# A change to a kernel

A Trainium2 kernel in raw Bass. Each change is traced through the code before it is run; then its result is given, and at the end why.

## The inputs

From the reference program:

~~~python
D_MODEL = 1024
BATCH = 1
SEQ = 1024
DEPTH = 1
CHUNK = 64
EPS = 1e-6
SSM_HEADS = 16
SSM_HEAD_DIM = 64
SSM_D_INNER = SSM_HEADS * SSM_HEAD_DIM
SSM_GROUPS = 2
SSM_STATE = 128
SSM_CONV = 4
SSM_XBC = SSM_D_INNER + 2 * SSM_GROUPS * SSM_STATE
GDN_HEADS = 8
GDN_DK = 128
GDN_DV = 128
GDN_KEY = GDN_HEADS * GDN_DK
GDN_VAL = GDN_HEADS * GDN_DV
GDN_CONV = 4
GDN_QKV = 2 * GDN_KEY + GDN_VAL
D_FF = 4 * D_MODEL
FFN_CONV = 3
PLE_DIM = 256
IN_SIZES = (SSM_D_INNER, SSM_XBC, SSM_HEADS, GDN_QKV, GDN_VAL, GDN_HEADS, GDN_HEADS, 2 * D_MODEL)
IN_SPLITS = tuple(sum(IN_SIZES[:j + 1]) for j in range(len(IN_SIZES) - 1))
D_IN = sum(IN_SIZES)
kernel_name = 'hybrid_ssd_deltanet_parallel_gated_block'
~~~

## The kernel

This version passes the check below. Parts that the changes do not touch are left out, as marked.

~~~python
import numpy as np
import concourse.bass as bass
from concourse import mybir
from concourse.alu_op_type import AluOpType as ALU
from contextlib import ExitStack
D_MODEL, SEQ = 1024, 1024
P = 128
KD = D_MODEL // P
NCH = SEQ // P
SSM_HEADS, SSM_HEAD_DIM, SSM_GROUPS = 16, 64, 2
HPG = SSM_HEADS // SSM_GROUPS
GDN_HEADS, GDN_DK = 8, 128
PLE_DIM = 256
D_FF = 4096
EPS = 1e-6
XBC_T, QKV_T, Z_T, GATE_T, MG_T = 12, 24, 8, 8, 16
# ... lines 17 to 24 left out
N_SPILL = 68
FFN_GROUPS = D_FF // (2 * P)
NBUF = 4
BIG = 1.0e30
TM_DT, TM_CUM, TM_EXP, TM_BETA, TM_WD, TM_LAST, N_TM = range(7)
N_LEVEL = 7
def hybrid_block_kernel(nc, x, p, g_mix_pre, w_in, conv_ssm_w, conv_ssm_b, ssm_dt_bias, ssm_a_log, ssm_d, ssm_norm_g,
# ... lines 32 to 40 left out
    x_cm = scratch("x_cm", [KD, P, SEQ])
    p_cm = scratch("p_cm", [2, P, SEQ])
    x1_cm = scratch("x1_cm", [KD, P, SEQ])
# ... lines 44 to 47 left out
    def sb(name, shape, dt=f32, c=None):
        return (c or ctx).enter_context(nc.sbuf_tensor(name, shape, dt))
    def sem(name):
        return ctx.enter_context(nc.semaphore(name))
    w_raw = sb("w_raw", [P, 2, 2048])
    w_hi = sb("w_hi", [P, 2, 1024], f32r)
    w_lo = sb("w_lo", [P, 2, 1024], f32r)
    ident = sb("ident", [P, P])
    ones = sb("ones", [P, P])
    eps_t = sb("eps_t", [P, 1])
# ... lines 58 to 68 left out
    def pcol(name, i=0):
        return par_f[:, PR[name] + i:PR[name] + i + 1]
    def pcol_at(name, i, it, per):
        return par_f[:, ds(it * per + (PR[name] + i), 1)]
    ps = ctx.enter_context(nc.psum_tensor("ps", [P, 8, 512], f32))
    def buf(b):
        return ps[:, 2 * b:2 * b + 2, :].rearrange("p a n -> p (a n)")
# ... lines 76 to 86 left out
    sub = ExitStack()
# ... lines 88 to 93 left out
    sub = ExitStack()
# ... lines 95 to 130 left out
    ph2.close()
    ph12.close()
    ph3 = ExitStack()
    act_hi3 = sb("act_hi3", [P, KD, SEQ], f32r, ph3)
    act_lo3 = sb("act_lo3", [P, KD, SEQ], f32r, ph3)
    tile3 = sb("tile3", [P, KD, SEQ], f32, ph3)
    ring3 = sb("ring3", [P, 2, SEQ], f32, ph3)
# ... lines 138 to 146 stand in the diff
    f_lo = sb("f_lo", [P, 2, 2, SEQ], f32r, sub)
    fa = sb("fa", [P, 2, SEQ], f32, sub)
    xin3 = sb("xin3", [P, SEQ + 4], f32, sub)
    sub.close()
# ... lines 151 to 159 stand in the diff
    p_rows = p.rearrange("l o (t q) d -> q (l o t) d", q=P)
    out_rows = out.rearrange("o (t q) d -> (o t) q d", q=P)
    w_in_k = w_in.rearrange("l (k q) n -> q (l k) n", q=P)
    spill_c = spill.rearrange("j q t -> q j t")
    def weights_k(w):
        return w.rearrange("l (k q) n -> q (l k) n", q=P)
# ... lines 166 to 175 left out
    unit_begun = sem("unit_begun")
    pool_met, dve_met = sem("pool_met"), sem("dve_met")
    split_done = sem("split_done")
    tile_done = [sem(f"tile_done{i}") for i in range(NBUF)]
    tile_free = [sem(f"tile_free{i}") for i in range(NBUF)]
    norm_sq = sem("norm_sq")
    norm_sum = sem("norm_sum")
    pads_done = sem("pads_done")
    norm_rs = sem("norm_rs")
    norm_h = sem("norm_h")
    hi_done = sem("hi_done")
    lo_done = sem("lo_done")
# ... lines 188 to 201 left out
        sem(n) for n in ("state_zero", "iota_done", "xd_ready", "xcd_ready", "inv_init", "s_ssm_dec", "s_gdn_dec"))
    xt_done, bt_done, vt_done, kt_done, nt_done, yt_done, ot_done = (
        sem(n) for n in ("xt_done", "bt_done", "vt_done", "kt_done", "nt_done", "yt_done", "ot_done"))
    sc_done, qk_sum, gram_mm, diag_done, off_done, st_done, yssq_done = (
        sem(n) for n in ("sc_done", "qk_sum", "gram_mm", "diag_done", "off_done", "st_done", "yssq_done"))
    prod_done, upd_mm, ks_done, qs_done, vn_done, o_done, ds_done = (
        sem(n) for n in ("prod_done", "upd_mm", "ks_done", "qs_done", "vn_done", "o_done", "ds_done"))
    qk_sq, qk_rs, dec_exp, b_copied, prod_copied, vn_copied, ysq_done, yrs_done, osq_done, orst_done = (
        sem(n) for n in ("qk_sq", "qk_rs", "dec_exp", "b_copied", "prod_copied", "vn_copied", "ysq_done", "yrs_done",
                         "osq_done", "orst_done"))
    cs_ready, x_scaled, v_scaled, qk_normed, k_scaled, m_ready, gram_done = (
        sem(n) for n in ("cs_ready", "x_scaled", "v_scaled", "qk_normed", "k_scaled", "m_ready", "gram_done"))
    mask_step, y_sum, s_ssm_new, y_mid, y_out, inv_step = (
        sem(n) for n in ("mask_step", "y_sum", "s_ssm_new", "y_mid", "y_out", "inv_step"))
    r_step, qs_scaled, s_gdn_new, o_sum, o_ssq, o_normed, yg_out = (
        sem(n) for n in ("r_step", "qs_scaled", "s_gdn_new", "o_sum", "o_ssq", "o_normed", "yg_out"))
    y_c = y_cm.rearrange("j q t -> q j t")
    N_CONST, N_PARAM_DMA = 15, 14
    def branch_weights(which, n):
        return weights_k((w_br_ssm, w_br_gdn)[which])[:, :, n * 256:(n + 1) * 256]
    y_in, mg_in, res_in, res4_in, out_kept = (
        [sem(f"{n}{i}") for i in range(2)] for n in ("y_in", "mg_in", "res_in", "res4_in", "out_kept"))
# ... lines 224 to 229 stand in the diff
    U_SMALL, U_PROJ = 0, 1
    O_PAR, O_X, O_P, O_NORM0, O_SMALL = 0, 1, 9, 11, 12
    O_XBC = 13
# ... lines 233 to 237 left out
    O_MG = O_GATE + GATE_T
    O_BRS = O_MG + MG_T
    U_BRS = 1 + N_SPILL
# ... lines 241 to 251 left out
    def uses(o0, n, it=None, per=0):
        c = (o0 + n) // NBUF
        return (o0 + n) % NBUF, c if it is None else it * (per // NBUF) + c
    def wait_tile(eng, o0, n=0, it=None, per=0):
        b, c = uses(o0, n, it, per)
        eng.wait_ge(tile_done[b], c + 1)
        return b
    def wait_buffer(eng, o0, n=0, it=None, per=0):
        b, c = uses(o0, n, it, per)
        if it is not None or c > 0:
            eng.wait_ge(tile_free[b], c)
        return b
    def raw_count(q0, n, it=None, per=0):
# ... lines 265 to 269 left out
    def load_block(eng, src, q0, n, it=None, per=0):
        slot, _ = raw_count(q0, n, it, per)
        if it is None:
            if q0 + n >= 2:
                eng.wait_ge(split_done, 4 * (q0 + n) - 6)
        else:
            eng.wait_ge(split_done, it * (4 * per) + (4 * (q0 + n) - 6))
        eng.dma_start(w_raw[:, slot, :].rearrange("p (k n) -> p k n", k=src.shape[1]), src).then_inc(raw_in[slot], 16)
    def split_unit(pool, u0, n, it=None, per=0, k=KD):
        u = u0 + n
        q = (u + 1) // 2
        slot, half = u % 2, (u + 1) % 2
        if u == 0:
            pool.wait_ge(small_in, 64)
            half = 0
# ... lines 285 to 300 left out
    def pe_unit(pe, u0, o0, n, it=None, per=0, mov=None, ready=None, per_o=None):
        mov_hi, mov_lo = mov
        u = u0 + n
        slot = u % 2
# ... lines 305 to 320 left out
    def pe_norm(pe, o, ring, nth):
        b = wait_buffer(pe, o)
        for k in range(KD):
            pe.wait_ge(norm_sq, KD * nth + k + 1)
            for half in range(2):
                last = nc.tensor.matmul(ps[:, 2 * b + half, :], ones[:, :], ring[:, k % 2, half * 512:half * 512 + 512],
                                        start=(k == 0), stop=(k == KD - 1))
            last.then_inc(norm_sum if k < KD - 1 else tile_done[b], 1)
    def act_norm_factor(act, o, rs, nth):
        b = wait_tile(act, o)
        nc.scalar.activation(rs[:, :], buf(b), ACT.Ln, scale=1.0 / D_MODEL, bias=eps_t[:, 0:1]).then_inc(tile_free[b], 1)
        act.wait_ge(tile_free[b], uses(o, 0)[1] + 1)
        nc.scalar.activation(rs[:, :], rs[:, :], ACT.Exp, scale=-0.5).then_inc(norm_rs, 1)
    def act_norm(act, o, src, ring, rs, nth, ready=None):
# ... lines 335 to 341 left out
    def dve_scale_split(dve, gname, src, ring, rs, hi, lo, nth, base):
        def low(k):
            dve.wait_ge(hi_done, base + k + 1)
            nc.vector.tensor_tensor(lo[:, k, :], ring[:, k % 2, :], hi[:, k, :].bitcast(f32), ALU.subtract).then_inc(lo_done, 1)
        dve.wait_ge(norm_rs, nth + 1)
        for k in range(KD):
            if k >= 2:
                dve.wait_ge(lo_done, base + k - 1)
            nc.vector.scalar_tensor_tensor(out=ring[:, k % 2, :], in0=src[:, k, :], scalar=pcol(gname, k), in1=rs[:, :],
                                           op0=ALU.mult, op1=ALU.mult).then_inc(norm_h, 1)
            if k >= 1:
                low(k - 1)
        low(KD - 1)
    HEAD_SP, HEAD_L, TM_SRC, TM_END = 14, 15, 2, 3
    def head_softplus(dve):
        v, step = nc.vector, [0]
# ... lines 358 to 722 left out
        v, step = nc.vector, [0]
# ... lines 724 to 737 left out
    def dve_mixer(dve):
# ... lines 739 to 757 left out
        with dve.Fori(0, NCH) as c:
# ... lines 759 to 824 left out
            for lv in range(1, N_LEVEL):
                for batch in range(2):
                    base = 4 * (lv - 1) + 2 * batch if lv < N_LEVEL - 1 else 4 * (lv - 1) + batch - 1
# ... lines 828 to 863 left out
            for batch in range(2):
# ... lines 865 to 867 left out
                v.tensor_tensor(s_gdn[:, h, :], hd(bank(batch), HA), s_gdn[:, h, :], ALU.add).then_inc(s_gdn_new, 1)
                after(dve, o_done, c * 2 + (batch + 1))
                v.tensor_tensor(qs[:, h, :], hd(bank(6 + batch), HA), qs[:, h, :], ALU.add).then_inc(o_sum, 1)
# ... lines 871 to 906 stand in the diff
    L_Y, L_MIX, L_FFN, L_X2 = KD, 3 * KD, 4 * KD, 5 * KD
    def sp_tail(sp):
        blocks = [2]
        def next_block():
            if blocks[0] < len(branch_blocks):
                load_block(sp, branch_blocks[blocks[0]], Q_BRS, blocks[0])
                blocks[0] += 1
        after(sp, ys_kept, 16 * NCH)
        after(sp, yg_kept, 16 * (NCH + 1))
        for which in range(2):
            for k in range(KD):
                i = which * KD + k
                if k >= 2 or which:
                    sp.wait_ge(lo_done, L_Y + i - 1)
                sp.dma_start(ring3[:, k % 2, :], y_cm[i][:, P * which:P * which + SEQ]).then_inc(y_in[k % 2], 16)
            for j in range(8):
                i = which * 8 + j
                if j % 2 == 0:
                    next_block()
# ... lines 926 to 987 stand in the diff
        wh, wl = (w[:, slot, :].rearrange("p (k n) -> p k n", k=2) for w in (w_hi, w_lo))
        for n in range(4):
            b = wait_buffer(pe, o, n, it, po)
            for k in range(2):
                for half in range(2):
                    dst = ps[:, 2 * b + half, :]
                    c = slice(half * 512, half * 512 + 512)
                    first = nc.tensor.matmul(dst, wh[:, k, n * P:(n + 1) * P], mov_hi[:, k, c], start=(k == 0), stop=False)
                    if n == 0 and k == 0 and half == 0:
                        first.then_inc(unit_begun, 1)
                    nc.tensor.matmul(dst, wh[:, k, n * P:(n + 1) * P], mov_lo[:, k, c], start=False, stop=False)
                    last = nc.tensor.matmul(dst, wl[:, k, n * P:(n + 1) * P], mov_hi[:, k, c], start=False, stop=(k == 1))
# ... lines 1000 to 1041 stand in the diff
            if which:
                b = wait_tile(act, O_BRG - 1)
            for k in range(KD):
                act.wait_ge(y_in[k % 2], 16 * (4 * which + k // 2 + 1))
                a(act_hi3[:, k, :], ring3[:, k % 2, :], ACT.Copy, scale=1.0 if which else pcol("ssm_norm_g", k)).then_inc(hi_done, 1)
        b = wait_tile(act, O_WO - 1)
# ... lines 1048 to 1069 stand in the diff
                t = 2 * g + i
                act.wait_ge(fconv, at_it(it, 12, 3 * t + 3))
                a(fa[:, i, :], fa[:, i, :], ACT.Gelu_apprx_tanh).then_inc(gelu_done, 1)
            for i in range(2):
                b, c = uses(o, 2 + i, it, PO)
                act.wait_ge(tile_free[b], c + 1)
# ... lines 1076 to 1132 stand in the diff
                hi = act_hi3[:, k, :].bitcast(f32)
                if which:
                    v.tensor_tensor(act_lo3[:, k, :], ring3[:, k % 2, :], hi, ALU.subtract).then_inc(lo_done, 1)
                else:
                    v.scalar_tensor_tensor(out=act_lo3[:, k, :], in0=ring3[:, k % 2, :], scalar=pcol("ssm_norm_g", k), in1=hi,
                                           op0=ALU.mult, op1=ALU.subtract).then_inc(lo_done, 1)
            for j in range(8):
                b = wait_tile(dve, (O_BRS, O_BRG)[which], j)
# ... lines 1141 to 1146 left out
                else:
                    if j >= 2:
                        dve.wait_ge(mixed, KD + j - 1)
                    v.tensor_tensor(sq3[:, j % 2, :], buf(b), mg3[:, j % 2, :], ALU.mult).then_inc(tile_free[b], 1)
                    dve.wait_ge(tile_free[b], uses(O_BRG, j)[1] + 1)
                    nc.vector.sem_inc(gated, 1)
                    v.tensor_tensor(tile3[:, j, :], tile3[:, j, :], sq3[:, j % 2, :], ALU.add).then_inc(mixed, 1)
# ... lines 1154 to 1165 stand in the diff
        def gu(it, g, u, q, o):
            for i in range(2):
                t = 2 * g + i
                def col_of(name, n):
                    return pcol(name, n) if it is None else pcol_at(name, n, it, 4)
                b = wait_tile(dve, o, i, it, PO)
                if it is not None or t > 0:
# ... lines 1173 to 1181 left out
            for i in range(2):
# ... lines 1183 to 1185 left out
                if it is not None or g > 0:
                    dve.wait_ge(f_lo_done, at_it(it, 4, t - 1))
                v.tensor_tensor(ring3[:, i, :], buf(b), fa[:, i, :], ALU.mult).then_inc(tile_free[b], 1)
            for i in range(2):
                t = 2 * g + i
                dve.wait_ge(f_hi_done, at_it(it, 4, t + 1))
                v.tensor_tensor(f_lo[:, g % 2, i, :], ring3[:, i, :], f_hi[:, g % 2, i, :].bitcast(f32), ALU.subtract).then_inc(f_lo_done, 1)
        def dn(it, g, u, q, o):
# ... lines 1194 to 1243 stand in the diff
            if t >= 2:
                b, c = uses(O_X, t - 2)
                sp.wait_ge(tile_done[b], c + 1)
            sp.dma_start(xrow[:, t % 2, :], x_rows[t]).then_inc(x_in[t % 2], 16)
# ... lines 1248 to 1254 left out
        for kind, col, tiles, j0, o0 in PROJ:
            def load(it, n):
                if n % 2 == 0:
                    c0 = col + P * n
                    src = w_in_k[:, :, c0:c0 + 2 * P] if it is None else w_in_k[:, :, ds(it * (4 * P) + c0, 2 * P)]
# ... lines 1260 to 1264 left out
    def _(pool):
# ... lines 1266 to 1275 left out
        for m, op, base, fill in ((ident, ALU.not_equal, 0, 1.0), (tri, ALU.is_ge, 0, 0.0), (m_incl, ALU.is_ge, 0, -BIG),
                                  (m_strict, ALU.is_gt, 0, -BIG)):
# ... lines 1278 to 1281 left out
        for kind, col, tiles, j0, o0 in PROJ:
# ... lines 1283 to 1286 left out
    def _(pe):
# ... lines 1288 to 1306 left out
        mov = (act_hi, act_lo)
        pe_unit(pe, U_SMALL, O_SMALL, 0, mov=mov, ready=(lo_done, 0))
        for kind, col, tiles, j0, o0 in PROJ:
# ... lines 1310 to 1351 left out
        for half in range(2):
            v = ssm_d.rearrange("o (k two) -> two (o k)", two=2)[half:half + 1, :]
            act.dma_start(d_ch[64 * half:64 * half + 64, :], v.broadcast_to([64, KD]), allow_slow_non_contiguous=True).then_inc(params_in, 16)
        for row, n, bias, a_log in ((ROW_DT, SSM_HEADS, ssm_dt_bias, ssm_a_log), (ROW_A, GDN_HEADS, gdn_dt_bias, gdn_a_log),
                                    (ROW_U, GDN_HEADS, gdn_dt_bias, gdn_a_log)):
# ... lines 1357 to 1389 left out
        for kind, col, tiles, j0, o0 in PROJ:
# ... lines 1391 to 1439 left out
        for kind, col, tiles, j0, o0 in PROJ:
# ... lines 1441 to 1490 left out
~~~

## The check

Each version is built for the chip and then run in the instruction-level simulator with its race detector on. The run must end, and the outputs must be finite and agree with the reference within bounds. A version can fail by a data race, a semaphore race, a deadlock, NaN or inf, wrong values, a read of memory that it has not written, or a refusal by the build. The simulator fills memory that was never written with NaN and refuses most reads of bytes that still belong to an earlier tile.

## Change 1, to the kernel above

~~~diff
--- before.py
+++ after.py
@@ -138,9 +138,9 @@
     sub = ExitStack()
     mg3 = sb("mg3", [P, 2, SEQ], f32, sub)
     sq3 = sb("sq3", [P, 2, SEQ], f32, sub)
-    res3 = sb("res3", [P, 2, SEQ], f32, sub)
+    res3 = sb("res3", [P, KD, SEQ], f32, sub)
     rs3 = sb("rs3", [P, SEQ], f32, sub)
-    acc3 = sb("acc3", [P, SEQ], f32, sub)
+    acc3 = sb("acc3", [P, 2, SEQ], f32, sub)
     sub.close()
     sub = ExitStack()
     f_hi = sb("f_hi", [P, 2, 2, SEQ], f32r, sub)
@@ -151,9 +151,15 @@
     sub = ExitStack()
     pj = sb("pj", [P, KD, SEQ], f32, sub)
     fa_again = sb("fa_again", [P, 2, SEQ], f32, sub)
-    p_hi4 = sb("p_hi4", [P, 2, SEQ], f32r, sub)
-    p_lo4 = sb("p_lo4", [P, 2, SEQ], f32r, sub)
+    rs4 = sb("rs4", [P, SEQ], f32, sub)
     res4 = sb("res4", [P, 2, SEQ], f32, sub)
+    sub_p = ExitStack()
+    p_hi4 = sb("p_hi4", [P, 2, SEQ], f32r, sub_p)
+    p_lo4 = sb("p_lo4", [P, 2, SEQ], f32r, sub_p)
+    sub_p.close()
+    sub_p = ExitStack()
+    out_st = sb("out_st", [P, 2, SEQ], f32, sub_p)
+    sub_p.close()
     sub.close()
     ph3.close()
     x_rows = x.rearrange("o (t q) d -> (o t) q d", q=P)
@@ -224,6 +230,7 @@
     p4_in, x1_kept = sem("p4_in"), sem("x1_kept")
     gated, mixed, acc_done, x1_step, x2_step, e_done, fin_step = (
         sem(n) for n in ("gated", "mixed", "acc_done", "x1_step", "x2_step", "e_done", "fin_step"))
+    late_sum, late_ln = sem("late_sum"), sem("late_ln")
     sq_done, gelu_done, f_hi_done, p_hi_done, fconv, f_lo_done, p_lo_done = (
         sem(n) for n in ("sq_done", "gelu_done", "f_hi_done", "p_hi_done", "fconv", "f_lo_done", "p_lo_done"))
     block = ctx.enter_context(nc.Block())
@@ -871,36 +878,64 @@
         out_sums(NCH)
         out_scale(NCH)
         out_gate(NCH)
-    U_BRG, U_WO, U_FFN = U_BRS + 8, U_BRS + 16, U_BRS + 24
+    HALF = SEQ // 2
+    U_BRG, U_WO, U_F0 = U_BRS + 8, U_BRS + 16, U_BRS + 32
+    U_F1 = U_F0 + 8
     Q_BRS = 1 + N_SPILL // 2
-    Q_FFN = Q_BRS + 12
+    Q_F0 = Q_BRS + 16
+    Q_F1 = Q_F0 + 4
     O_BRG, O_WO = O_BRS + 8, O_BRS + 16
-    O_N1 = O_WO + 8
-    O_N2 = O_N1 + 1
-    O_FFN = O_N2 + 1
+    O_WO_PAIR = [[O_WO + i for i in (0, 1, 2, 3)], [O_WO + i for i in (4, 6, 7, 9)]]
+    O_N1, O_N2 = O_WO + 5, O_WO + 8
+    O_F0 = O_WO + 10
+    O_F1 = O_F0 + 4
     FFN_ITERS = (FFN_GROUPS - 2) // 2
     GU_U, DN_U, GU_Q, DN_Q, GU_O, DN_O = 4, 2, 2, 1, 4, 8
-    U_LOOP, Q_LOOP, O_LOOP = U_FFN + 2 * GU_U + DN_U, Q_FFN + 2 * GU_Q + DN_Q, O_FFN + 2 * GU_O + DN_O
+    U_LOOP, Q_LOOP, O_LOOP = U_F1 + GU_U + DN_U, Q_F1 + GU_Q + DN_Q, O_F1 + GU_O + DN_O
     PU, PQ, PO = 2 * (GU_U + DN_U), 2 * (GU_Q + DN_Q), 2 * (GU_O + DN_O)
     U_LAST, Q_LAST, O_LAST = U_LOOP + FFN_ITERS * PU, Q_LOOP + FFN_ITERS * PQ, O_LOOP + FFN_ITERS * PO
-    O_N3 = O_LAST + DN_O
-    U_PP, Q_PP, O_PP = U_LAST + DN_U, Q_LAST + DN_Q, O_N3 + 1
-    U_PG, Q_PG, O_PG = U_PP + 2, Q_PP + 1, O_PP + 8
-    O_N4 = O_PG + 8
-    O_OUT = O_N4 + 1
+    O_LAST_PAIR = [[O_LAST + i for i in (0, 1, 2, 3)], [O_LAST + i for i in (4, 5, 7, 8)]]
+    U_PP, Q_PP, O_PP = U_LAST + DN_U, Q_LAST + DN_Q, O_LAST + 9
+    O_PP_TILE = [O_PP + i for i in (0, 1, 3, 4, 5, 6, 7, 8)]
+    O_N3 = [O_LAST + 6, O_PP + 2]
+    U_PG, Q_PG, O_PG = U_PP + 2, Q_PP + 1, O_PP + 9
+    O_PG_PAIR = [[O_PG + i for i in (0, 1, 2, 3)], [O_PG + i for i in (4, 6, 7, 12)]]
+    O_N4 = [O_PG + 5, O_PG + 13]
+    O_OUT = [O_PG + i for i in (8, 9, 10, 11, 14, 15, 16, 17)]
     def at_it(it, per, const):
         return const if it is None else it * per + const
-    def ffn_steps(eng, gate_up, down):
-        gate_up(None, 0, U_FFN, Q_FFN, O_FFN)
-        gate_up(None, 1, U_FFN + GU_U, Q_FFN + GU_Q, O_FFN + GU_O)
-        down(None, 0, U_FFN + 2 * GU_U, Q_FFN + 2 * GU_Q, O_FFN + 2 * GU_O)
+    def in_half(h):
+        return slice(h * HALF, h * HALF + HALF)
+    def pair_of(t, h, m):
+        return t[:, 2 * m:2 * m + 2, in_half(h)]
+    def by_two(ap):
+        return ap.rearrange("p (a n) -> p a n", a=2)
+    SQUARES = [("n1", 0, 0), ("n1", 0, 1), ("n1", 0, 2), ("n1", 0, 3), ("n1", 1, 0), ("n1", 1, 1),
+               ("n2", 0, 0), ("n2", 0, 1), ("n2", 0, 2), ("n2", 0, 3), ("n1", 1, 2), ("n1", 1, 3),
+               ("n2", 1, 0), ("n2", 1, 1), ("n2", 1, 2), ("n2", 1, 3)] + \
+        [(name, h, m) for name in ("n3", "n4") for h in range(2) for m in range(4)]
+    ADDED = [s for s in SQUARES if s[2]]
+    RS_COUNT = {("n1", 0): 2, ("n2", 0): 3, ("n1", 1): 4, ("n2", 1): 5, ("n3", 0): 6, ("n3", 1): 7, ("n4", 0): 8, ("n4", 1): 9}
+    STEP = {"S0": 1, "S1": 2, "S2": 3, "S3": 4, "A0": 5, "S4": 6, "S5": 7, "A1": 8, "S6": 9, "S7": 10, "A2": 11, "A3": 12}
+    def acc_of(name, h):
+        return {"n1": mg3, "n2": acc3, "n3": fa, "n4": fa}[name][:, h, :]
+    def squares_of(name):
+        return sq3 if name in ("n1", "n2") else ring3
+    def rs_of(name, h):
+        return (rs3 if name in ("n1", "n2") else rs4)[:, in_half(h)]
+    def adds_before(name, h):
+        return ADDED.index((name, h, 3)) + 1
+    def ffn_steps(eng, first, gate_up, down):
+        first()
+        gate_up(None, 1, U_F1, Q_F1, O_F1)
+        down(None, 0, U_F1 + GU_U, Q_F1 + GU_Q, O_F1 + GU_O)
         with eng.Fori(0, FFN_ITERS) as it:
             for i in range(2):
                 u, q, o = U_LOOP + i * PU // 2, Q_LOOP + i * PQ // 2, O_LOOP + i * PO // 2
                 gate_up(it, 2 + i, u, q, o)
                 down(it, 1 + i, u + GU_U, q + GU_Q, o + GU_O)
-    branch_blocks = [branch_weights(w, n) for w in range(2) for n in range(4)] + \
-        [weights_k(w_out)[:, :, n * 256:(n + 1) * 256] for n in range(4)]
+    wo_blocks = [weights_k(w_out)[:, :, n * 256:(n + 1) * 256] for n in range(4)]
+    branch_blocks = [branch_weights(w, n) for w in range(2) for n in range(4)] + wo_blocks + wo_blocks
     w_gate_k, w_up_k, w_pg_k = weights_k(w_ffn_gate), weights_k(w_ffn_up), weights_k(w_ple_gate)
     w_down_k = w_ffn_down.rearrange("l (g k q) n -> g q (l k) n", k=2, q=P)
     w_pp_k = weights_k(w_ple_proj)
@@ -926,62 +961,86 @@
                 if i >= 2:
                     sp.wait_ge(gated, i - 1)
                 sp.dma_start(mg3[:, j % 2, :], spill[J_MG + i]).then_inc(mg_in[j % 2], 16)
+        sp.dma_start(res3[:, :, :], x_cm.rearrange("k q t -> q k t")).then_inc(res_in[0], 16)
         while blocks[0] < len(branch_blocks):
             next_block()
+        def first_load():
+            for n in range(4):
+                load_block(sp, (w_gate_k, w_up_k)[n % 2][:, :, 0:256], Q_F0, n)
         def gu_load(it, g, u, q, o):
             for i, w in enumerate((w_gate_k, w_up_k)):
                 c0 = 256 * g
                 src = w[:, :, c0:c0 + 256] if it is None else w[:, :, ds(it * 512 + c0, 256)]
                 load_block(sp, src, q, i, it, PQ)
-            if it is None and g == 0:
-                for k in range(KD):
-                    if k >= 2:
-                        sp.wait_ge(x1_step, 2 * (k - 1))
-                    sp.dma_start(res3[:, k % 2, :], x_cm[k]).then_inc(res_in[k % 2], 16)
         def dn_load(it, g, u, q, o):
             src = w_down_k[g] if it is None else w_down_k[ds(it * 2 + g, 1)].rearrange("g q k n -> (g q) k n")
             load_block(sp, src, q, 0, it, PQ)
-        ffn_steps(sp, gu_load, dn_load)
+        ffn_steps(sp, first_load, gu_load, dn_load)
         sp.dma_start(res4[:, :, :], p_cm.rearrange("k q t -> q k t")).then_inc(p4_in, 16)
         dn_load(None, FFN_GROUPS - 1, U_LAST, Q_LAST, O_LAST)
         load_block(sp, w_pp_k, Q_PP, 0)
-        for k in range(KD):
-            sp.wait_ge(p_lo_done, 2)
-            sp.wait_ge(x1_kept, 16)
-            if k >= 2:
-                sp.wait_ge(x2_step, 2 * (k - 1))
-            sp.dma_start(res4[:, k % 2, :], x1_cm[k]).then_inc(res4_in[k % 2], 16)
-        for n in range(4):
-            load_block(sp, w_pg_k[:, :, n * 256:(n + 1) * 256], Q_PG, n)
+        load_block(sp, w_pg_k[:, :, 0:256], Q_PG, 0)
+        def x1_load(h, m):
+            i = 4 * h + m
+            if i < 2:
+                sp.wait_ge(p_lo_done, 2)
+                sp.wait_ge(x1_kept, 32)
+            else:
+                sp.wait_ge(x2_step, 12 * ((i - 2) // 4) + STEP[f"A{(i - 2) % 4}"])
+            sp.dma_start(by_two(res4[:, i % 2, :]), x1_cm[2 * m:2 * m + 2, :, in_half(h)].rearrange("k q t -> q k t")
+                         ).then_inc(res4_in[i % 2], 16)
+        x1_load(0, 0)
+        x1_load(0, 1)
+        load_block(sp, w_pg_k[:, :, 256:512], Q_PG, 1)
+        for i in range(2, 8):
+            x1_load(i // 4, i % 4)
+        for n in range(2, 8):
+            load_block(sp, w_pg_k[:, :, (n % 4) * 256:(n % 4 + 1) * 256], Q_PG, n)
         for t in range(NCH):
-            b, c = uses(O_OUT, t)
+            b, c = uses(O_OUT[t], 0)
             sp.wait_ge(tile_free[b], c + 1)
-            sp.dma_start(out_rows[t], ring3[:, t % 2, :]).then_inc(out_kept[t % 2], 16)
+            sp.dma_start(out_rows[t], out_st[:, t % 2, :]).then_inc(out_kept[t % 2], 16)
         for i in range(2):
             sp.wait_ge(out_kept[i], 16 * (NCH // 2))
         sp.wait_ge(xt_kept, 16)
         sp.wait_ge(pt_kept, 16)
     def pool_tail(pool):
-        for n in range(1, 24):
+        for n in range(1, 32):
             split_unit(pool, U_BRS, n)
+        def first_split():
+            for n in range(8):
+                split_unit(pool, U_F0, n)
         def gu_split(it, g, u, q, o):
             for n in range(GU_U):
                 split_unit(pool, u, n, it, PU)
         def dn_split(it, g, u, q, o):
             for n in range(DN_U):
                 split_unit(pool, u, n, it, PU, k=2)
-        ffn_steps(pool, gu_split, dn_split)
+        ffn_steps(pool, first_split, gu_split, dn_split)
         dn_split(None, FFN_GROUPS - 1, U_LAST, Q_LAST, O_LAST)
         for n in range(2):
             split_unit(pool, U_PP, n, k=2)
-        for n in range(8):
+        for n in range(16):
             split_unit(pool, U_PG, n)
-    def pe_sum(pe, o, acc, nth):
-        b = wait_buffer(pe, o)
-        pe.wait_ge(acc_done, KD * (nth + 1))
-        for half in range(2):
-            last = nc.tensor.matmul(ps[:, 2 * b + half, :], ones[:, :], acc[:, half * 512:half * 512 + 512], start=True, stop=True)
-        last.then_inc(tile_done[b], 1)
+    def pe_half(pe, u, dst, half, mov, lo_from=None):
+        slot = u % 2
+        pe.wait_ge(split_done, 2 * u + 2)
+        for k in range(KD):
+            if lo_from is not None:
+                pe.wait_ge(lo_done, lo_from(k))
+            wh, wl = (w[:, slot, k * P:(k + 1) * P] for w in (w_hi, w_lo))
+            first = nc.tensor.matmul(dst, wh, mov[0][:, k, in_half(half)], start=(k == 0), stop=False)
+            if k == 0:
+                first.then_inc(unit_begun, 1)
+            nc.tensor.matmul(dst, wh, mov[1][:, k, in_half(half)], start=False, stop=False)
+            last = nc.tensor.matmul(dst, wl, mov[0][:, k, in_half(half)], start=False, stop=(k == KD - 1))
+        return last
+    def pe_sum(pe, dst, name, h):
+        pe.wait_ge(acc_done, adds_before(name, h))
+        acc = acc_of(name, h)
+        for i in range(2):
+            last = nc.tensor.matmul(dst, ones[:, :], acc[:, in_half(i)], start=(i == 0), stop=(i == 1))
+        return last
     def pe_short(pe, u, o, it, pu, po, mov_hi, mov_lo):
         slot = u % 2
         pe.wait_ge(split_done, at_it(it, 2 * pu, 2 * u + 2))
@@ -1000,42 +1059,142 @@
             last.then_inc(tile_done[b], 1)
     def pe_tail(pe):
         mov = (act_hi3, act_lo3)
-        for u0, o0, base in ((U_BRS, O_BRS, L_Y), (U_BRG, O_BRG, L_Y + KD), (U_WO, O_WO, L_MIX)):
+        for u0, o0, base in ((U_BRS, O_BRS, L_Y), (U_BRG, O_BRG, L_Y + KD)):
             with pe.Fori(0, 2) as it:
                 for n in range(4):
                     pe_unit(pe, u0, o0, n, it, 4, mov=mov, ready=(lo_done, base) if n == 0 else None)
-        pe_sum(pe, O_N1, acc3, 0)
-        pe_norm(pe, O_N2, sq3, 1)
+        def lone_sum(o, name, h):
+            b = wait_buffer(pe, o)
+            pe_sum(pe, ps[:, 2 * b, :], name, h).then_inc(tile_done[b], 1)
+        def wo_pair(h, m):
+            b = wait_buffer(pe, O_WO_PAIR[h][m])
+            for i in range(2):
+                last = pe_half(pe, U_WO + 8 * h + 2 * m + i, ps[:, 2 * b + i, :], h, mov,
+                               (lambda k: L_MIX + k + 1) if h + m + i == 0 else None)
+            last.then_inc(tile_done[b], 1)
+        for m in range(4):
+            wo_pair(0, m)
+        wo_pair(1, 0)
+        lone_sum(O_N1, "n1", 0)
+        wo_pair(1, 1)
+        wo_pair(1, 2)
+        lone_sum(O_N2, "n2", 0)
+        wo_pair(1, 3)
+        def first_gu():
+            bufs = [wait_buffer(pe, O_F0, n) for n in range(4)]
+            for n in range(4):
+                pe_half(pe, U_F0 + n, ps[:, 2 * bufs[n], :], 0, mov, (lambda k: L_FFN + k // 2 + 1) if n == 0 else None)
+                if n == 0:
+                    pe_sum(pe, ps[:, 2 * bufs[3] + 1, :], "n1", 1).then_inc(late_sum, 1)
+            pe_sum(pe, ps[:, 2 * bufs[2] + 1, :], "n2", 1).then_inc(late_sum, 1)
+            for n in range(4):
+                if n >= 2:
+                    pe.wait_ge(late_ln, 4 - n)
+                if n == 2:
+                    pe.wait_ge(late_ln, 2)
+                last = pe_half(pe, U_F0 + 4 + n, ps[:, 2 * bufs[n] + 1, :], 1, mov,
+                               (lambda k: L_FFN + 4 + k // 2 + 1) if n == 0 else None)
+                last.then_inc(tile_done[bufs[n]], 1)
         def gu(it, g, u, q, o):
             for n in range(GU_U):
-                first = it is None and g == 0 and n == 0
-                pe_unit(pe, u, o, n, it, PU, mov=mov, ready=(lo_done, L_FFN) if first else None, per_o=PO)
+                pe_unit(pe, u, o, n, it, PU, mov=mov, per_o=PO)
         def dn(it, g, u, q, o):
             pe.wait_ge(f_lo_done, at_it(it, 4, 2 * g + 2))
             for n in range(DN_U):
                 pe_short(pe, u + n, o + 4 * n, it, PU, PO, f_hi[:, g % 2], f_lo[:, g % 2])
-        ffn_steps(pe, gu, dn)
-        dn(None, FFN_GROUPS - 1, U_LAST, Q_LAST, O_LAST)
-        pe_sum(pe, O_N3, fa[:, 0, :], 1)
+        ffn_steps(pe, first_gu, gu, dn)
+        def last_dn_pair(h, m):
+            g = FFN_GROUPS - 1
+            u = U_LAST + m // 2
+            b = wait_buffer(pe, O_LAST_PAIR[h][m])
+            pe.wait_ge(split_done, 2 * u + 2)
+            wh, wl = (w[:, u % 2, :].rearrange("p (k n) -> p k n", k=2) for w in (w_hi, w_lo))
+            fh, fl = f_hi[:, g % 2], f_lo[:, g % 2]
+            for i in range(2):
+                dst = ps[:, 2 * b + i, :]
+                c = slice((2 * m + i) % 4 * P, (2 * m + i) % 4 * P + P)
+                for k in range(2):
+                    first = nc.tensor.matmul(dst, wh[:, k, c], fh[:, k, in_half(h)], start=(k == 0), stop=False)
+                    if h == 0 and m == 0 and i == 0 and k == 0:
+                        first.then_inc(unit_begun, 1)
+                    mid = nc.tensor.matmul(dst, wh[:, k, c], fl[:, k, in_half(h)], start=False, stop=False)
+                    last = nc.tensor.matmul(dst, wl[:, k, c], fh[:, k, in_half(h)], start=False, stop=(k == 1))
+            last.then_inc(tile_done[b], 1)
+        pe.wait_ge(f_lo_done, D_FF // P)
+        for m in range(4):
+            last_dn_pair(0, m)
+        last_dn_pair(1, 0)
+        last_dn_pair(1, 1)
+        pe.wait_ge(tile_done[uses(O_LAST_PAIR[1][1], 0)[0]], uses(O_LAST_PAIR[1][1], 0)[1] + 1)
+        pe.sem_inc(unit_begun, 1)
+        lone_sum(O_N3[0], "n3", 0)
+        last_dn_pair(1, 2)
+        last_dn_pair(1, 3)
         pe.wait_ge(p_lo_done, 2)
-        for n in range(2):
-            pe_short(pe, U_PP + n, O_PP + 4 * n, None, 0, 0, p_hi4, p_lo4)
-        with pe.Fori(0, 2) as it:
-            for n in range(4):
-                pe_unit(pe, U_PG, O_PG, n, it, 4, mov=mov, ready=(lo_done, L_X2) if n == 0 else None)
-        pe_sum(pe, O_N4, fa[:, 0, :], 2)
-        pe.wait_ge(fin_step, 2 * KD)
-        for t in range(NCH):
-            b = wait_buffer(pe, O_OUT, t)
-            for k in range(KD):
-                last = nc.tensor.transpose(buf(b)[:, k * P:(k + 1) * P], pj[:, k, t * P:(t + 1) * P], ident[:, :])
+        for j in range(8):
+            u = U_PP + j // 4
+            b = wait_buffer(pe, O_PP_TILE[j])
+            pe.wait_ge(split_done, 2 * u + 2)
+            wh, wl = (w[:, u % 2, :].rearrange("p (k n) -> p k n", k=2) for w in (w_hi, w_lo))
+            c = slice(j % 4 * P, j % 4 * P + P)
+            for k in range(2):
+                for half in range(2):
+                    dst = ps[:, 2 * b + half, :]
+                    first = nc.tensor.matmul(dst, wh[:, k, c], p_hi4[:, k, in_half(half)], start=(k == 0), stop=False)
+                    if j % 4 == 0 and k == 0 and half == 0:
+                        first.then_inc(unit_begun, 1)
+                    nc.tensor.matmul(dst, wh[:, k, c], p_lo4[:, k, in_half(half)], start=False, stop=False)
+                    last = nc.tensor.matmul(dst, wl[:, k, c], p_hi4[:, k, in_half(half)], start=False, stop=(k == 1))
             last.then_inc(tile_done[b], 1)
-    def act_square(act, nth, j, src, ring):
-        if j >= 2:
-            act.wait_ge(acc_done, KD * nth + j - 1)
-        nc.scalar.activation(ring[:, j % 2, :], src, ACT.Square).then_inc(sq_done, 1)
+            if j == 1:
+                lone_sum(O_N3[1], "n3", 1)
+        def pg_pair(h, m):
+            b = wait_buffer(pe, O_PG_PAIR[h][m])
+            for i in range(2):
+                last = pe_half(pe, U_PG + 8 * h + 2 * m + i, ps[:, 2 * b + i, :], h, mov,
+                               (lambda k: L_X2 + 4 * h + k // 2 + 1) if m + i == 0 else None)
+            last.then_inc(tile_done[b], 1)
+        def out_transposes(h):
+            pe.wait_ge(fin_step, 12 * (h + 1))
+            for t in range(4 * h, 4 * h + 4):
+                b = wait_buffer(pe, O_OUT[t])
+                for k in range(KD):
+                    last = nc.tensor.transpose(buf(b)[:, k * P:(k + 1) * P], pj[:, k, t * P:(t + 1) * P], ident[:, :])
+                last.then_inc(tile_done[b], 1)
+        for m in range(4):
+            pg_pair(0, m)
+        pg_pair(1, 0)
+        lone_sum(O_N4[0], "n4", 0)
+        pg_pair(1, 1)
+        pg_pair(1, 2)
+        out_transposes(0)
+        pg_pair(1, 3)
+        lone_sum(O_N4[1], "n4", 1)
+        out_transposes(1)
     def act_tail(act):
         a = nc.scalar.activation
+        def square(name, h, m, src):
+            if m == 0:
+                dst = acc_of(name, h)
+            else:
+                i = ADDED.index((name, h, m))
+                if i >= 2:
+                    act.wait_ge(acc_done, i - 1)
+                dst = squares_of(name)[:, i % 2, :]
+            a(by_two(dst), src, ACT.Square).then_inc(sq_done, 1)
+        def factor(name, h, o):
+            b = wait_tile(act, o)
+            rs = rs_of(name, h)
+            a(rs, ps[:, 2 * b, :], ACT.Ln, scale=1.0 / D_MODEL, bias=eps_t[:, 0:1]).then_inc(tile_free[b], 1)
+            act.wait_ge(tile_free[b], uses(o, 0)[1] + 1)
+            a(rs, rs, ACT.Exp, scale=-0.5).then_inc(norm_rs, 1)
+        def late_factor(name, nth):
+            b, _ = uses(O_F0, 3 - nth)
+            rs = rs_of(name, 1)
+            act.wait_ge(late_sum, nth + 1)
+            a(rs, ps[:, 2 * b + 1, :], ACT.Ln, scale=1.0 / D_MODEL, bias=eps_t[:, 0:1]).then_inc(late_ln, 1)
+            act.wait_ge(late_ln, nth + 1)
+            a(rs, rs, ACT.Exp, scale=-0.5).then_inc(norm_rs, 1)
         after(act, ys_kept, 16 * NCH)
         after(act, yg_kept, 16 * (NCH + 1))
         for which in range(2):
@@ -1048,22 +1207,36 @@
         for k in range(KD):
             act.wait_ge(mixed, KD + k + 1)
             a(act_hi3[:, k, :], tile3[:, k, :], ACT.Copy).then_inc(hi_done, 1)
-        for j in range(8):
-            b = wait_tile(act, O_WO, j)
-            act.wait_ge(lo_done, L_MIX + KD)
-            act_square(act, 0, j, buf(b), sq3)
-            a(tile3[:, j, :], buf(b), ACT.Copy).then_inc(tile_free[b], 1)
-        act_norm_factor(act, O_N1, rs3, 1)
-        for k in range(KD):
-            if k >= 2:
-                act.wait_ge(norm_sum, KD - 1 + k - 1)
-            act.wait_ge(x1_step, 2 * k + 2)
-            a(sq3[:, k % 2, :], tile3[:, k, :], ACT.Square).then_inc(norm_sq, 1)
-        act.dma_start(x1_cm.rearrange("k q t -> q k t"), tile3[:, :, :]).then_inc(x1_kept, 16)
-        act_norm_factor(act, O_N2, rs3, 2)
-        for k in range(KD):
-            act.wait_ge(norm_h, KD + k + 1)
-            a(act_hi3[:, k, :], ring3[:, k % 2, :], ACT.Copy).then_inc(hi_done, 1)
+        def wo_out(h, m):
+            o = O_WO_PAIR[h][m]
+            b = wait_tile(act, o)
+            if h + m == 0:
+                act.wait_ge(lo_done, L_MIX + KD)
+            square("n1", h, m, by_two(buf(b)))
+            a(pair_of(tile3, h, m), by_two(buf(b)), ACT.Copy).then_inc(tile_free[b], 1)
+        def x1_squares(h):
+            for m in range(4):
+                act.wait_ge(x1_step, 12 * h + STEP[f"A{m}"])
+                square("n2", h, m, pair_of(tile3, h, m))
+            act.dma_start(x1_cm[:, :, in_half(h)].rearrange("k q t -> q k t"), tile3[:, :, in_half(h)]).then_inc(x1_kept, 16)
+        def h_highs(h):
+            for m in range(4):
+                act.wait_ge(norm_h, KD + 8 * h + 2 * m + 2)
+                a(pair_of(act_hi3, h, m), by_two(ring3[:, m % 2, :]), ACT.Copy).then_inc(hi_done, 1)
+        for m in range(4):
+            wo_out(0, m)
+        wo_out(1, 0)
+        factor("n1", 0, O_N1)
+        wo_out(1, 1)
+        x1_squares(0)
+        wo_out(1, 2)
+        factor("n2", 0, O_N2)
+        h_highs(0)
+        wo_out(1, 3)
+        late_factor("n1", 0)
+        x1_squares(1)
+        late_factor("n2", 1)
+        h_highs(1)
         act.wait_ge(lo_done, L_FFN + KD)
         def gu(it, g, u, q, o):
             for i in range(2):
@@ -1076,57 +1249,88 @@
                 if it is not None or g >= 2:
                     wait_tile(act, o - 1, 0, it, PO)
                 a(f_hi[:, g % 2, i, :], ring3[:, i, :], ACT.Copy).then_inc(f_hi_done, 1)
-        ffn_steps(act, gu, lambda *_: None)
+        ffn_steps(act, lambda: gu(None, 0, U_F0, Q_F0, O_F0), gu, lambda *_: None)
         act.wait_ge(p4_in, 16)
         for k in range(2):
             a(p_hi4[:, k, :], res4[:, k, :], ACT.Copy).then_inc(p_hi_done, 1)
         act.wait_ge(f_lo_done, D_FF // P)
-        for j in range(8):
-            b, c = uses(O_LAST, j)
+        def dn_square(h, m):
+            b, c = uses(O_LAST_PAIR[h][m], 0)
             act.wait_ge(tile_free[b], c + 1)
-            act_square(act, 1, j, tile3[:, j, :], ring3)
-        act_norm_factor(act, O_N3, fa[:, 1, :], 3)
-        for k in range(KD):
-            b = wait_tile(act, O_PP, k)
-            a(pj[:, k, :], buf(b), ACT.Copy).then_inc(tile_free[b], 1)
-            act.wait_ge(x2_step, 2 * k + 2)
-            a(act_hi3[:, k, :], tile3[:, k, :], ACT.Copy).then_inc(hi_done, 1)
-        for j in range(8):
-            if j >= 2:
-                act.wait_ge(e_done, j - 1)
+            square("n3", h, m, pair_of(tile3, h, m))
+        def pp_out(j):
+            b = wait_tile(act, O_PP_TILE[j])
+            a(pj[:, j, :], buf(b), ACT.Copy).then_inc(tile_free[b], 1)
+        def x2_high(h, m):
+            act.wait_ge(x2_step, 12 * h + STEP[f"A{m}"])
+            a(pair_of(act_hi3, h, m), pair_of(tile3, h, m), ACT.Copy).then_inc(hi_done, 1)
+        for m in range(4):
+            dn_square(0, m)
+        dn_square(1, 0)
+        dn_square(1, 1)
+        factor("n3", 0, O_N3[0])
+        dn_square(1, 2)
+        dn_square(1, 3)
+        pp_out(0)
+        pp_out(1)
+        factor("n3", 1, O_N3[1])
+        pp_out(2)
+        x2_high(0, 0)
+        pp_out(3)
+        x2_high(0, 1)
+        pp_out(4)
+        x2_high(0, 2)
+        x2_high(0, 3)
+        for j in range(5, 8):
+            pp_out(j)
+        for m in range(4):
+            x2_high(1, m)
+        def pg_out(h, m):
+            i = 4 * h + m
+            if i >= 2:
+                act.wait_ge(e_done, i - 1)
             else:
-                act.wait_ge(x2_step, 2 * KD)
-            b = wait_tile(act, O_PG, j)
-            a(res4[:, j % 2, :], buf(b), ACT.Sigmoid).then_inc(tile_free[b], 1)
-            if j >= 1:
-                act.wait_ge(e_done, j)
-                act_square(act, 2, j - 1, pj[:, j - 1, :], ring3)
-        act.wait_ge(e_done, 8)
-        act_square(act, 2, 7, pj[:, 7, :], ring3)
-        act_norm_factor(act, O_N4, fa[:, 1, :], 4)
-        for t in range(NCH):
-            if t % 2:
-                continue
+                act.wait_ge(x2_step, 24)
+            b = wait_tile(act, O_PG_PAIR[h][m])
+            a(res4[:, i % 2, :], buf(b), ACT.Sigmoid).then_inc(tile_free[b], 1)
+            act.wait_ge(e_done, i + 1)
+            square("n4", h, m, pair_of(pj, h, m))
+        def out_copy(t):
             if t >= 2:
-                act.wait_ge(out_kept[t % 2], 16 * (t // 2))
-            b = wait_tile(act, O_OUT, t)
-            a(ring3[:, t % 2, :], buf(b), ACT.Copy).then_inc(tile_free[b], 1)
-    def dve_square_sum(dve, nth, j, ring, acc):
-        dve.wait_ge(sq_done, KD * nth + j + 1)
-        if j == 0:
-            nc.vector.tensor_copy(acc, ring[:, 0, :]).then_inc(acc_done, 1)
-        else:
-            dve.wait_ge(acc_done, KD * nth + j)
-            nc.vector.tensor_tensor(acc, acc, ring[:, j % 2, :], ALU.add).then_inc(acc_done, 1)
-    def dve_residual(dve, gname, rs, res, res_sem, step):
-        for k in range(KD):
-            nc.vector.scalar_tensor_tensor(out=tile3[:, k, :], in0=tile3[:, k, :], scalar=pcol(gname, k), in1=rs,
-                                           op0=ALU.mult, op1=ALU.mult).then_inc(step, 1)
-            dve.wait_ge(step, 2 * k + 1)
-            dve.wait_ge(res_sem[k % 2], 16 * (k // 2 + 1))
-            nc.vector.tensor_tensor(tile3[:, k, :], tile3[:, k, :], res[:, k % 2, :], ALU.add).then_inc(step, 1)
+                act.wait_ge(out_kept[0], 16 * (t // 2))
+            b = wait_tile(act, O_OUT[t])
+            a(out_st[:, 0, :], buf(b), ACT.Copy).then_inc(tile_free[b], 1)
+        for m in range(4):
+            pg_out(0, m)
+        pg_out(1, 0)
+        factor("n4", 0, O_N4[0])
+        pg_out(1, 1)
+        pg_out(1, 2)
+        out_copy(0)
+        out_copy(2)
+        pg_out(1, 3)
+        factor("n4", 1, O_N4[1])
+        out_copy(4)
+        out_copy(6)
     def dve_tail(dve):
         v = nc.vector
+        def square_sum(name, h, m):
+            i = ADDED.index((name, h, m))
+            acc = acc_of(name, h)
+            dve.wait_ge(sq_done, SQUARES.index((name, h, m)) + 1)
+            if m > 1:
+                dve.wait_ge(acc_done, i)
+            v.tensor_tensor(acc, acc, squares_of(name)[:, i % 2, :], ALU.add).then_inc(acc_done, 1)
+        def scale_add(t, gname, rs, h, step, add):
+            dve.wait_ge(norm_rs, RS_COUNT[rs, h])
+            for k in range(KD):
+                v.scalar_tensor_tensor(out=t[:, k, in_half(h)], in0=t[:, k, in_half(h)], scalar=pcol(gname, k),
+                                       in1=rs_of(rs, h), op0=ALU.mult, op1=ALU.mult).then_inc(step, 1)
+                if k in (3, 5, 7):
+                    dve.wait_ge(step, 12 * h + STEP[f"S{k - 2}"])
+                    add(h, (k - 3) // 2, 12 * h)
+            dve.wait_ge(step, 12 * h + STEP["S7"])
+            add(h, 3, 12 * h)
         for which in range(2):
             for k in range(KD):
                 dve.wait_ge(hi_done, L_Y + KD * which + k + 1)
@@ -1154,12 +1358,43 @@
         for k in range(KD):
             dve.wait_ge(hi_done, L_MIX + k + 1)
             v.tensor_tensor(act_lo3[:, k, :], tile3[:, k, :], act_hi3[:, k, :].bitcast(f32), ALU.subtract).then_inc(lo_done, 1)
-        for j in range(8):
-            dve_square_sum(dve, 0, j, sq3, acc3[:, :])
-        dve.wait_ge(norm_rs, 2)
-        dve.wait_ge(tile_free[uses(O_WO, 7)[0]], uses(O_WO, 7)[1] + 1)
-        dve_residual(dve, "g_mix_post", rs3[:, :], res3, res_in, x1_step)
-        dve_scale_split(dve, "g_ffn_pre", tile3, ring3, rs3, act_hi3, act_lo3, 2, L_FFN)
+        def x1_add(h, m, base):
+            dve.wait_ge(res_in[0], 16)
+            v.tensor_tensor(pair_of(tile3, h, m), pair_of(tile3, h, m), pair_of(res3, h, m), ALU.add).then_inc(x1_step, 1)
+        def out_norm(h):
+            b, c = uses(O_WO_PAIR[h][3], 0)
+            dve.wait_ge(tile_free[b], c + 1)
+            scale_add(tile3, "g_mix_post", "n1", h, x1_step, x1_add)
+        def h_low(h, m):
+            dve.wait_ge(hi_done, L_FFN + 4 * h + m + 1)
+            v.tensor_tensor(pair_of(act_lo3, h, m), by_two(ring3[:, m % 2, :]), pair_of(act_hi3, h, m).bitcast(f32),
+                            ALU.subtract).then_inc(lo_done, 1)
+        def ffn_norm(h):
+            dve.wait_ge(norm_rs, RS_COUNT["n2", h])
+            for m in range(4):
+                if m >= 2:
+                    dve.wait_ge(lo_done, L_FFN + 4 * h + m - 1)
+                for i in range(2):
+                    v.scalar_tensor_tensor(out=ring3[:, m % 2, in_half(i)], in0=tile3[:, 2 * m + i, in_half(h)],
+                                           scalar=pcol("g_ffn_pre", 2 * m + i), in1=rs_of("n2", h),
+                                           op0=ALU.mult, op1=ALU.mult).then_inc(norm_h, 1)
+                if m >= 1:
+                    h_low(h, m - 1)
+            h_low(h, 3)
+        for m in range(1, 4):
+            square_sum("n1", 0, m)
+        out_norm(0)
+        square_sum("n1", 1, 1)
+        for m in range(1, 4):
+            square_sum("n2", 0, m)
+        square_sum("n1", 1, 2)
+        ffn_norm(0)
+        square_sum("n1", 1, 3)
+        out_norm(1)
+        for m in range(1, 4):
+            square_sum("n2", 1, m)
+        dve.wait_ge(lo_done, L_FFN + 4)
+        ffn_norm(1)
         dve.wait_ge(lo_done, L_FFN + KD)
         v.memset(xin3[:, 0:2], 0.0).then_inc(pads_done, 1)
         dve.wait_ge(pads_done, 3)
@@ -1194,50 +1429,58 @@
             for j in range(8):
                 b = wait_tile(dve, o, j, it, PO)
                 if it is None and g == 0:
-                    dve.wait_ge(x1_kept, 16)
+                    dve.wait_ge(x1_kept, 32)
                     v.tensor_copy(tile3[:, j, :], buf(b)).then_inc(tile_free[b], 1)
                 else:
                     v.tensor_tensor(tile3[:, j, :], buf(b), tile3[:, j, :], ALU.add).then_inc(tile_free[b], 1)
-        ffn_steps(dve, gu, dn)
+        ffn_steps(dve, lambda: gu(None, 0, U_F0, Q_F0, O_F0), gu, dn)
         for k in range(2):
             dve.wait_ge(p_hi_done, k + 1)
             v.tensor_tensor(p_lo4[:, k, :], res4[:, k, :], p_hi4[:, k, :].bitcast(f32), ALU.subtract).then_inc(p_lo_done, 1)
-        for j in range(8):
-            b = wait_tile(dve, O_LAST, j)
-            v.tensor_tensor(tile3[:, j, :], buf(b), tile3[:, j, :], ALU.add).then_inc(tile_free[b], 1)
-            if j >= 1:
-                dve_square_sum(dve, 1, j - 1, ring3, fa[:, 0, :])
-        dve_square_sum(dve, 1, 7, ring3, fa[:, 0, :])
-        dve.wait_ge(norm_rs, 4)
-        for k in range(KD):
-            v.scalar_tensor_tensor(out=tile3[:, k, :], in0=tile3[:, k, :], scalar=pcol("g_ffn_post", k), in1=fa[:, 1, :],
-                                   op0=ALU.mult, op1=ALU.mult).then_inc(x2_step, 1)
-            dve.wait_ge(x2_step, 2 * k + 1)
-            dve.wait_ge(res4_in[k % 2], 16 * (k // 2 + 1))
-            v.tensor_tensor(tile3[:, k, :], tile3[:, k, :], res4[:, k % 2, :], ALU.add).then_inc(x2_step, 1)
-            if k >= 1:
-                dve.wait_ge(hi_done, L_X2 + k)
-                v.tensor_tensor(act_lo3[:, k - 1, :], tile3[:, k - 1, :], act_hi3[:, k - 1, :].bitcast(f32), ALU.subtract).then_inc(lo_done, 1)
-        dve.wait_ge(hi_done, L_X2 + KD)
-        v.tensor_tensor(act_lo3[:, 7, :], tile3[:, 7, :], act_hi3[:, 7, :].bitcast(f32), ALU.subtract).then_inc(lo_done, 1)
-        for j in range(8):
-            b, c = uses(O_PG, j)
+        def dn_add(h, m):
+            b = wait_tile(dve, O_LAST_PAIR[h][m])
+            v.tensor_tensor(pair_of(tile3, h, m), by_two(buf(b)), pair_of(tile3, h, m), ALU.add).then_inc(tile_free[b], 1)
+        for h in range(2):
+            for m in range(4):
+                dn_add(h, m)
+                if m >= 2:
+                    square_sum("n3", h, m - 1)
+            square_sum("n3", h, 3)
+        def x2_add(h, m, base):
+            i = 4 * h + m
+            dve.wait_ge(res4_in[i % 2], 16 * (i // 2 + 1))
+            v.tensor_tensor(pair_of(tile3, h, m), pair_of(tile3, h, m), by_two(res4[:, i % 2, :]), ALU.add).then_inc(x2_step, 1)
+        for h in range(2):
+            scale_add(tile3, "g_ffn_post", "n3", h, x2_step, x2_add)
+            for m in range(4):
+                dve.wait_ge(hi_done, L_X2 + 4 * h + m + 1)
+                v.tensor_tensor(pair_of(act_lo3, h, m), pair_of(tile3, h, m), pair_of(act_hi3, h, m).bitcast(f32),
+                                ALU.subtract).then_inc(lo_done, 1)
+        def e_gate(h, m):
+            b, c = uses(O_PG_PAIR[h][m], 0)
             dve.wait_ge(tile_free[b], c + 1)
-            v.tensor_tensor(pj[:, j, :], pj[:, j, :], res4[:, j % 2, :], ALU.mult).then_inc(e_done, 1)
-            if j >= 1:
-                dve_square_sum(dve, 2, j - 1, ring3, fa[:, 0, :])
-        dve_square_sum(dve, 2, 7, ring3, fa[:, 0, :])
-        dve.wait_ge(norm_rs, 5)
-        for k in range(KD):
-            v.scalar_tensor_tensor(out=pj[:, k, :], in0=pj[:, k, :], scalar=pcol("g_ple_post", k), in1=fa[:, 1, :],
-                                   op0=ALU.mult, op1=ALU.mult).then_inc(fin_step, 1)
-            dve.wait_ge(fin_step, 2 * k + 1)
-            v.tensor_tensor(pj[:, k, :], pj[:, k, :], tile3[:, k, :], ALU.add).then_inc(fin_step, 1)
-        for t in range(1, NCH, 2):
+            v.tensor_tensor(pair_of(pj, h, m), pair_of(pj, h, m), by_two(res4[:, m % 2, :]), ALU.mult).then_inc(e_done, 1)
+            if m >= 1:
+                square_sum("n4", h, m)
+        def fin_add(h, m, base):
+            v.tensor_tensor(pair_of(pj, h, m), pair_of(pj, h, m), pair_of(tile3, h, m), ALU.add).then_inc(fin_step, 1)
+        def out_copy(t):
             if t >= 2:
                 dve.wait_ge(out_kept[1], 16 * (t // 2))
-            b = wait_tile(dve, O_OUT, t)
-            v.tensor_copy(ring3[:, 1, :], buf(b)).then_inc(tile_free[b], 1)
+            b = wait_tile(dve, O_OUT[t])
+            v.tensor_copy(out_st[:, 1, :], buf(b)).then_inc(tile_free[b], 1)
+        for m in range(4):
+            e_gate(0, m)
+        e_gate(1, 0)
+        e_gate(1, 1)
+        scale_add(pj, "g_ple_post", "n4", 0, fin_step, fin_add)
+        e_gate(1, 2)
+        out_copy(1)
+        out_copy(3)
+        e_gate(1, 3)
+        scale_add(pj, "g_ple_post", "n4", 1, fin_step, fin_add)
+        out_copy(5)
+        out_copy(7)
     @block.sync
     def _(sp):
         for t in range(NCH):
~~~

### Trace

1. Hunks in order.
- Buffers: `res3` grows to [P, KD, SEQ], `acc3` to [P, 2, SEQ]; `rs4` and `out_st` are new, and `out_st` overlays `p_hi4`/`p_lo4`.
- Semaphores: `late_sum`, `late_ln`.
- Constants: U/Q/O numbering, `SQUARES`, `RS_COUNT`, `STEP`.
- sp_tail: one `res3` load, W_out blocks loaded twice, x1 in pairs, PG blocks twice, `out_st` stores.
- pool_tail: 31 tail units, 8 first FFN units, 16 PG units.
- pe_tail: half-sequence matmuls, sums in spare banks.
- act_tail and dve_tail: per-half squares, factors, residuals, gates, output copies.

2. Tile numbers. Is every O index used once, in buffer order on PE? NBUF is 4. O_WO offsets: pairs 0,1,2,3, then 4, N1 at 5, 6, 7, N2 at 8, 9. PE order is wo(0,0..3), wo(1,0)=4, N1=5, wo(1,1)=6, wo(1,2)=7, N2=8, wo(1,3)=9. O_F0=O_WO+10, O_F1=O_F0+4. The loop needs alignment only through `(o0+n)//NBUF` with PO=24, a multiple of 4, so any base works. O_LAST: 0..3, 4, 5, N3=6, 7, 8; O_PP=+9: 0, 1, N3=2, 3..8; O_PG=+9: 0..3, 4, N4=5, 6, 7, then out 8..11, 12, N4=13, out 14..17. All match PE order.

3. Unit numbers. U_BRS+1..31 splits cover BRS 8, BRG 8, WO 16, so U_F0=U_BRS+32. F0 has 8 units, F1 4 and down 2, so U_LOOP=U_F1+6. Blocks: 16 branch blocks, Q_F0=Q_BRS+16, four loads for F0 (gate, up, gate, up), Q_F1=Q_F0+4; GU_Q 2 and DN_Q 1 follow. Slot parity: U_BRS=69, U_F0=101 and `q=(u+1)//2`, so q for u=101 is 51=Q_F0 (Q_BRS=35, +16). It agrees. Raw slot is then the q parity handled by `raw_count`, unprinted. PG: 16 units, 8 blocks; U_PG=U_PP+2, Q_PG=Q_PP+1. It agrees.

4. `unit_begun`. One increment per unit is expected by the splitter. `pe_half` increments at k=0 for each of its units. Down needs 2: `last_dn_pair` increments only at h=0, m=0, i=0, k=0, for U_LAST. The second comes from `pe.sem_inc(unit_begun, 1)` after a wait on `tile_done` of O_LAST_PAIR[1][1]. Does unit begun for u mean u−1's weights are finished with? Unit U_LAST is read by m=0,1 of both halves; the last is last_dn_pair(1,1), waited for before the increment. Unit U_LAST+1 is read by m=2,3 in half 0 earlier, under `split_done` 2u+2, which needs split of U_LAST+1 into the slot of U_LAST−1, allowed after U_LAST began. No cycle. After the delayed increment the splitter may overwrite U_LAST's slot with U_PP. U_PP's begin frees U_LAST+1, whose last reader last_dn_pair(1,3) precedes U_PP's matmul in order; matmuls start and complete in program order.

5. Branch tail: `first_gu`. Buffers F0+0..3 are all acquired. Units 0..3 write bank 2b of each; unit n=0 is followed by pe_sum n1/1 into bank 2*bufs[3]+1, and n2/1 goes into 2*bufs[2]+1. The late passes reuse banks 2b+1: n=2 waits `late_ln` ≥ 2, n=3 ≥ 1. `late_factor("n1",0)` uses uses(O_F0,3) and `("n2",1)` uses uses(O_F0,2), the same banks. ACT reads bank 2b+1 while PE writes bank 2b: different banks, so no collision.
Does any cycle arise? PE needs wait_buffer F0+0..3 = O_WO+10..13, whose predecessors are O_WO+6..9 (wo(1,1), wo(1,2), N2, wo(1,3)). ACT order: wo_out(1,2), factor n2/0, h_highs(0), wo_out(1,3), late_factor n1. PE's n=0 needs lo_done L_FFN+1..4, made by ffn_norm(0) and the h_highs(0) before wo_out(1,3). It closes.

6. Square order. SQUARES must equal ACT's order: n1/0 m0..3, n1/1 0, n1/1 1, n2/0 0..3, n1/1 2, n1/1 3, n2/1 0..3. ACT: wo_out(0,0..3), (1,0), factor, (1,1), x1_squares(0), (1,2), factor, h_highs, (1,3), late, x1_squares(1). It matches. n3: 0 then 1; n4: pg_out order 0 then 1. DVE consumes in ADDED order: n1/0 1-3, n1/1 1, n2/0 1-3, n1/1 2, n1/1 3, n2/1 1-3. It matches. For m=1, DVE's wait on sq_done covers the m=0 accumulator too, being earlier on ACT. At m>1 `acc_done ≥ i` covers the previous add.

7. Accumulators. n1 uses `mg3`, written over by ACT's squares: the last `mg3` reader is DVE's BRG multiply, gated through `mixed` and lo_done ≥ L_MIX+KD. `sq3` likewise. `res3` loads early: does the new region [P, 8, SEQ] overlie anything in use at that time? `sub` begins after ring3, over overlays used later (f_hi, pj); the earlier phase allocations lie below ph3, and after `ys_kept`/`yg_kept` waits sp already writes `ring3`/`mg3`. sp issues the load after the last mg_in load, which waited `gated`. Phase 3 memory lies over phase 1's `act_hi` and the mixer tensors; BRG loads mean the mixer is finished. `norm_rs` counts begin at 1 from the first norm; RS_COUNT 2,3,4,5 follows ACT order n1/0, n2/0, n1/1, n2/1.

8. Space. ph3 is act_hi3 32, act_lo3 32, tile3 32, ring3 8 = 104 KiB; sub adds mg3 8, sq3 8, res3 32, rs3 4, acc3 8 = 60, a growth of 28. The second sub is f_hi 16, f_lo 16, fa 8, xin3 4+ = 44; third pj 32, fa_again 8, rs4 4, res4 8, p_hi4/p_lo4 16 = 68 KiB, against 64 before. The growth of the peak is 4 KiB; the persistent total includes w_raw 16, w_hi 8, w_lo 8 and parts left out, so it cannot be summed; 104+68+32=204 KiB plus ident and ones 1 KiB makes 205, against about 208 usable, with params unprinted.

9. Overlays in sub three: pj 0–32 covers f_hi, f_lo; fa_again 32–40 equals fa; rs4 at 40–44 covers xin3 bytes 40–44, and res4 at 44–52 covers xin3's last 16 bytes. Formerly p_hi4 lay at 40 and res4 at 56. Now `res4` is DMA-written for p4 by sp right after the loop loads, with no wait but `load_block`'s. Can that reach xin3 while DVE still convolves? xin3 is [P, 1028] floats = 4112 bytes, from 40960 to 45072; res4 begins at 40960+4096=45056. So the last four floats of xin3, columns 1024..1027, overlap res4[:,0,0:4].10. Is xin3's tail used, and is the write ordered? Pads are `xin3[:, 0:2]`, so 1024 values of a width-3 convolution follow at columns 2..1025, which includes 1024 and 1025 in the overlap; the fill itself is among lines 1173–1181, left out. sp's order: the last loop block is down 14, whose wait `split_done ≥ 4q−6` covers only splits about two blocks back, roughly gate 15. Splits need `unit_begun` of earlier units and their raw loads, so they precede DVE's convolution of t=30,31. The next line is the `res4[:, :, :]` DMA with no wait on `fconv` or `f_lo_done`. DVE's xin3 traffic for group 15 needs `tile_done` of PE tiles still to be computed. Nothing orders the two. In the earlier layout res4 began at 56 KiB, clear of xin3, and ACT wrote p_hi4 over xin3 only after its own Gelu had waited on `fconv`.

11. Remaining places, briefly. x1 reloads: `x2_step` for i=2 waits A0, the reader of slot 0; i=6 waits 12+A0. `out_st` overlays p_hi4, whose reads by PE precede tile_done of the transposes. ACT's second `pg_out` at i ≥ 2 waits e_done i−1. STEP matches scale_add: S0–S3, A0, S4, S5, A1, S6, S7, A2, A3. These close.

12. Weighing: space is tight but cannot be totalled. The 16-byte overlap of `res4` with the end of `xin3` is met on ordinary schedules, as sp runs ahead of the last FFN group. The forecast is a data race between the p4 DMA and the convolution's accesses; wrong values or NaN would only follow from it.

Verdict before the run: it fails with a data race (chance of passing: 14 in 100).

### Result

The version failed with a data race.

~~~text
RaceCondition: Single-core race (core 0)
WRITE(xin3) without proper synchronization with prior op WRITE(res4) that updates p4_in to 16, but this WRITE only waited on p4_in >= 0. The prior op is SDMA packets on HWDGE queue of SP (qSPDynamicHW) engines 0,1,2,3,4,5,6,7,8,9,10,11,12,13,14,15 (#193 on engine 0).
Prior Instruction I-435 :  SP DMACopy out=[dt.float32@res4_set:[[2048, 128], [1024, 2], [1, 1024]]] in=[dt.float32@p_cm_set:[[1024, 128], [131072, 2], [1, 1024]]] queue=qSPDynamicHW mode=Copy oob_is_err=True cce_op=AluOpType.bypass single_packet=False ant_dge_precooked=True  update:S[p4_in]+=16
Current Instruction I-8690 : DVE TensorCopy wait:S[fconv]>=R[DVE_tmp_8687] out=[dt.float32@xin3_set+2:[[1028, 128], [1, 1024]]] in=[dt.float32@ps_set:[[4096, 128], [1, 1024]]]  update:S[tile_free0]++1
~~~

## Why change 1 failed

Another version passed the same check. Against the failing version:

~~~diff
--- before.py
+++ after.py
@@ -151,7 +151,7 @@
     sub = ExitStack()
     pj = sb("pj", [P, KD, SEQ], f32, sub)
     fa_again = sb("fa_again", [P, 2, SEQ], f32, sub)
-    rs4 = sb("rs4", [P, SEQ], f32, sub)
+    rs4 = sb("rs4", [P, SEQ + 4], f32, sub)
     res4 = sb("res4", [P, 2, SEQ], f32, sub)
     sub_p = ExitStack()
     p_hi4 = sb("p_hi4", [P, 2, SEQ], f32r, sub_p)
~~~

The message's pair is the SP copy into `res4` (I-435, `update:S[p4_in]+=16`) and DVE's loop copy into `xin3` (I-8690). The two tensors share bytes.

Offsets from the start of the reused region: f_hi 16, f_lo 16 and fa 8 KiB put `xin3`, [P, SEQ + 4] floats or 4112 bytes, at 40960 to 45072. In the third region pj 32, fa_again 8 and the new `rs4` 4 KiB put `res4` at 45056. I-8690 writes 1024 floats from column 2, so columns 1024 and 1025 land on the first 8 bytes of `res4`.

SP issues `sp.dma_start(res4[:, :, :], ...)` straight after its last loop load. `load_block` makes it wait only on `split_done`, not on the convolution. DVE waits on `fconv`, not `p4_in`, hence "only waited on p4_in >= 0".

Before the change `p_hi4` and `p_lo4` kept `res4` at 56 KiB. `rs4` at SEQ + 4 moves it past the end of `xin3`: a cure by placement, with no wait added.

The deciding rule comes from the message, and the Trainium skill's architecture overview also calls unsynchronised access to one memory a real hazard. A chip could be harmed: the late copy can overwrite two p values in each partition, or the DMA can replace convolution input. Not run.

The trace in hindsight. Steps 9 and 10 decided it: 45056 against 45072, and an SP load that no convolution semaphore holds back. The recount agrees, and `out=[dt.float32@xin3_set+2` confirms the columns 2..1025 that step 10 inferred across left-out lines.

Step 3 is false in one count: "U_BRS+1..31 splits cover BRS 8, BRG 8, WO 16". `range(1, 32)` is 31 units, while 8 + 8 + 16 is 32; the split of unit `U_BRS` itself is not among the printed lines. Step 1 is loose too: `out_st` is 8 KiB and overlays `p_hi4` alone, as step 11 has it, not `p_lo4`.

Step 8 left the space open: the failing version reached the simulator, so it fits. The passing version, which keeps every other line, settles in simulation the numbering, banks and waits of steps 2 to 7 and 11. Step 7's account of the earlier phases rested on left-out lines.

To carry over. When a change reorders tensors in a reused SBUF region, recompute each start in bytes, padding such as SEQ + 4 included, and check that a prefetch DMA into a moved tensor waits for the last user of every old tensor it now touches.
